# A change to a kernel

A Trainium2 kernel in raw Bass. Each change is traced through the code before it is run; then its result is given, and at the end why.

## The inputs

From the reference program:

~~~python
D_MODEL = 1024
BATCH = 1
SEQ = 512
DEPTH = 2
HEAD_DIM = 64
A_WIDTH = D_MODEL // 2
A_HEADS = A_WIDTH // HEAD_DIM
CHUNK = 128
B_WIDTH = D_MODEL // 2
CONV_WIDTH = 31
IN_WIDTH = 2 * A_WIDTH + 2 * B_WIDTH
ATTN_HEADS = D_MODEL // HEAD_DIM
DILATED_PATTERNS = ((128, 1), (512, 4), (2048, 16))
BLOCK = 128
ROPE_THETA = 10000.0
D_FF = 2816
FFN_CONV_WIDTH = 3
EPS = 1e-6
NEG = -1e30
NSA_Q_HEADS = 6
NSA_KV_HEADS = 2
NSA_HPG = NSA_Q_HEADS // NSA_KV_HEADS
NSA_WIDTH = NSA_Q_HEADS * HEAD_DIM
N_BRANCH = 3
NSA_KV_COLS = N_BRANCH * 2 * NSA_KV_HEADS * HEAD_DIM
CMP_BLOCK = 32
CMP_STRIDE = 16
CMP_HIDDEN = 64
SEL_BLOCK = 64
SEL_TOP_N = 16
WINDOW = 512
FORCE_SCORE = 1.0e4
GLA_HEADS = 6
GLA_DK = 32
GLA_DV = 64
GLA_WIDTH = GLA_HEADS * GLA_DV
GLA_GATE_RANK = 16
GLA_GATE_NORM = 16.0
GLA_CHUNK = 64
POOL_WINDOWS = (2, 4, 8, 16)
POOL_GROUPS = 4
POOL_GROUP = 64
POOL_WIDTH = POOL_GROUPS * POOL_GROUP
MIX_WIDTH = NSA_WIDTH + GLA_WIDTH + POOL_WIDTH
D_FF_2 = 4 * D_MODEL
def setup_inputs(seed=0):
    out = dict(first_inputs(seed))
    for name, value in second_inputs(seed + 1).items():
        if name != "x":
            out[name + "_2"] = value
    return out
def setup_inputs(seed=0):
    import zlib
    import numpy as np
    out = dict(_drawn_inputs(seed))
    spreads = {}
    factors = {'even_norm_g': 2.928,
     'even_b_in': 2.966,
     'even_v_ln_g': 8.0,
     'even_v_ln_b': 8.0,
     'even_b_s': 5.792,
     'even_conv_ln_g': 4.707,
     'even_conv_ln_b': 5.315,
     'odd_norm_g': 8.0,
     'ffn_norm_g': 2.909,
     'ffn_conv_b': 2.888,
     'cmp_pos_2': 22.687,
     'gla_b_gate_2': 8.0,
     'gla_norm_g_2': 23.32,
     'pool_scale_2': 22.406,
     'cmp_w1_2': 2.687}
    for name, (base, spread) in spreads.items():
        noise = np.random.default_rng([zlib.crc32(name.encode()), seed]).standard_normal(out[name].shape)
        drawn = base * np.exp(spread * noise) if base else spread * noise
        out[name] = jnp.asarray(drawn.astype(out[name].dtype))
    for name, factor in factors.items():
        out[name] = (out[name] * factor).astype(out[name].dtype)
    return out
~~~

## The kernel

This version passes the check below. Parts that the changes do not touch are left out, as marked.

~~~python
from contextlib import ExitStack
import numpy as np
import concourse.bass as bass
from concourse import mybir
F32 = mybir.dt.float32
F32R = mybir.dt.float32r
I32 = mybir.dt.int32
ALU = mybir.AluOpType
ACT = mybir.ActivationFunctionType
AX = mybir.AxisListType
P = 128
T = 512
TT = T // P
# ... lines 14 to 17 left out
HC = HALF // P
TAPS = 31
# ... lines 20 to 32 left out
GLA_CHUNK = 64
GLA_CHUNKS = T // GLA_CHUNK
DEPTH2 = 2
# ... lines 36 to 38 left out
ALPHA = float((2 * DEPTH2) ** 0.25)
# ... lines 40 to 44 left out
RANK = 16
# ... lines 46 to 48 left out
GATE_ROW = 32
# ... lines 50 to 67 left out
for _l in range(DEPTH2):
    VECS += [(f"gla_norm_g{_l}", 3), (f"pool_scale{_l}", 2), (f"ln1_g{_l}", DC), (f"ln1_b{_l}", DC),
             (f"ln2_g{_l}", DC), (f"ln2_b{_l}", DC)]
VEC_AT = {}
VEC_COLS = 0
for _n, _w in VECS:
# ... lines 74 to 80 stand in the diff
TAB_AT = {}
TAB_COLS = 0
for _n, _w in TABLES:
    TAB_AT[_n] = (TAB_COLS, _w)
    TAB_COLS += _w
TAB_EVEN = TAB_AT["swap2"][0]
# ... lines 87 to 92 left out
FIRST = 5
ADD = {n: 2 * HC + (FIRST + 1) * i for i, n in enumerate(f"ln{a}_{l}" for l in range(DEPTH2) for a in (1, 2))}
ORDER = (2, 3, 4, 5, 6, 7, 0, 1)
CENT = {n: 2 * HC + DC * i for i, n in enumerate(ADD)}
PART = {n: 1 + 2 * i for i, n in enumerate(ADD)}
NORM, _at = {}, 0
for _i, (_n, _w) in enumerate([("even", DC), ("v", HC), ("conv", HC), ("f0", DC), ("odd", DC), ("f1", DC), ("final", DC)]
# ... lines 100 to 105 stand in the diff
    _at += _w
H_FILL = {n: DC * i for i, n in enumerate(
    ["even", "even_out", "f0", "odd", "f1"] + [f"{a}{l}" for l in range(DEPTH2) for a in ("in", "out", "up")])}
XR = {n: DC * i for i, n in enumerate(
    ["f0", "odd", "f1", "final"] + [f"{a}{l}" for l in range(DEPTH2) for a in ("ln1_", "half", "ln2_")])}
def z_bank(s):
    return (s + (s >= Z_OG)) % 2
def make_tables():
    t = {}
# ... lines 115 to 120 stand in the diff
    for base in (0, HD):
        for d in range(half2):
            swap2[base + half2 + d, base + d] = -1.0
            swap2[base + d, base + half2 + d] = 1.0
    t["swap2"] = swap2
    pos = np.arange(T, dtype=np.float32)
    inv = (np.float32(10000.0) ** (-np.arange(half, dtype=np.float32) / np.float32(half))).astype(np.float32)
# ... lines 128 to 130 left out
    inv2 = (np.float32(500000.0) ** (-np.arange(half2, dtype=np.float32) * np.float32(2.0) / np.float32(16))).astype(np.float32)
    ang2 = (pos[None, :] * inv2[:, None]).astype(np.float32)
    cos2, sin2 = np.ones((HD, T)), np.zeros((HD, T))
# ... lines 134 to 136 left out
    same = (i[:, None] // GLA_CHUNK) == (i[None, :] // GLA_CHUNK)
    t["cumulate"] = same & (i[:, None] <= i[None, :])
    t["gla_mask"] = same & (i[:, None] <= i[None, :])
    t["head_mean"] = ((i[:, None] // HD) == (i[None, :] // HD)) / HD
    dist = P * (3 - np.arange(T)[None, :] // P) + i[:, None] - np.arange(T)[None, :] % P
# ... lines 142 to 145 left out
    token = P * np.arange(TT)[None, :, None] + i[:, None, None]
    last = CMP_STRIDE * np.arange(N_CMP)[None, None, :] + CMP_BLOCK - 1
    t["cmp_mask"] = np.where(last <= token, 0.0, BIG).reshape(P, TT * N_CMP)
    count, window = np.zeros((P, 2, POOL_PAD)), np.zeros((P, 2))
    for g, w in enumerate((2, 4, 8, 16)):
        rows = slice(HD * (g % 2), HD * (g % 2) + HD)
        count[rows, g // 2, :] = 1.0 / np.minimum(np.arange(POOL_PAD) + 1, w)
# ... lines 153 to 155 left out
    return np.concatenate([np.asarray(t[n], np.float32).reshape(P, w) for n, w in TABLES], axis=1)
def program(nc, wstream, xt, vecs, tables, spatial_w, spatial_b, gate_w, pool_w, cmp_w1, cmp_w2, cmp_p, out):
    with ExitStack() as ctx:
        def sb(name, shape, dt=F32, scope=ctx):
            return scope.enter_context(nc.sbuf_tensor(name, shape, dt))
        def sem(name):
            return ctx.enter_context(nc.semaphore(name))
        PS = ctx.enter_context(nc.psum_tensor("PS", [P, 8, T], F32))
        TAB = sb("TAB", [P, TAB_COLS])
        sb("FILL", [P, TAB_FILL])
        X = sb("X", [P, DC, T])
# ... lines 167 to 172 left out
        RSTD = sb("RSTD", [P, T])
        STD = sb("STD", [P, T])
        VEC = sb("VEC", [P, VEC_COLS])
        WARM = sb("WARM", [P, len(NORM)])
        def vec(name, j=0):
            return VEC[:, VEC_AT[name] + j:VEC_AT[name] + j + 1]
        def tab(name):
            at, w = TAB_AT[name]
            return TAB[:, at:at + w]
        with ExitStack() as even:
            NB = sb("NB", [P, DC, T], scope=even)
            CB = sb("CB", [P, HC, PAD + T], scope=even)
# ... lines 185 to 187 left out
            V = sb("V", [P, HC, T], scope=even)
# ... lines 189 to 194 left out
            RSTDV = sb("RSTDV", [P, T], scope=even)
        TAPD = Y[:].rearrange("p a b -> p (a b)")[:, 0:TAPS * P].rearrange("p (k m) -> p k m", m=P)
        with ExitStack() as ffn:
            sb("FILLF", [P, SCOPE_FILL], scope=ffn)
            NBF = sb("NBF", [P, DC, T], scope=ffn)
# ... lines 200 to 205 left out
        with ExitStack() as odd:
# ... lines 207 to 219 left out
            PB = sb("PB", [P, 2, 1280], scope=odd)
# ... lines 221 to 224 left out
        with ExitStack() as mixer:
# ... lines 226 to 251 left out
            PU = sb("PU", [P, 2, POOL_PAD + T], scope=mixer)
# ... lines 253 to 270 left out
        def keys_high(b, e, rows=slice(0, P)):
# ... lines 272 to 277 left out
        with ExitStack() as ffn2:
            sb("FILL2", [P, SCOPE_FILL], scope=ffn2)
            NB2 = sb("NB2", [P, DC, T], scope=ffn2)
# ... lines 281 to 293 left out
        y_done = sem("y_done")
        x_ready = sem("x_ready")
        h_hi = sem("h_hi")
        h_lo = sem("h_lo")
        n_sq = sem("n_sq")
        n_part = sem("n_part")
        n_sum = sem("n_sum")
# ... lines 301 to 306 stand in the diff
        e_z = sem("e_z")
        e_sig = sem("e_sig")
        e_glu = sem("e_glu")
        e_gelu = sem("e_gelu")
        e_conv = sem("e_conv")
        e_diag = sem("e_diag")
        e_conv3 = sem("e_conv3")
# ... lines 314 to 402 left out
        ROW_AT = {3: 0, 2: 512, 0: 896, 1: 1024}
# ... lines 404 to 409 left out
        def _(sp):
            def load_x(n):
                w = DC // X_PARTS
                sp.dma_start(X[:, n * w:(n + 1) * w, :], xt[:, n * w:(n + 1) * w, :]).then_inc(x_loaded[n], 16)
# ... lines 414 to 428 left out
            for n in range(DC):
                sp.wait_ge(x_new, DC * (2 * DEPTH2 - 1) + n + 1)
                sp.dma_start(out[:, n, :], X[:, n, :]).then_inc(out_stored, 16)
            sp.wait_ge(out_stored, 16 * DC)
        @block.gpsimd
        def _(pool):
# ... lines 435 to 439 left out
            for l in range(DEPTH2):
                pool.wait_ge(tile_done, L_IN[l])
                for dst, src in ((GW, gate_w), (PW, pool_w), (W2, cmp_w2), (CP, cmp_p), (W1, cmp_w1)):
                    pool.dma_start(dst[:], src[l]).then_inc(m_loaded, 16)
                pool.memset(PU[:, :, 0:POOL_PAD], 0.0)
                pool.memset(AT[:], 0.0).then_inc(m_zero, 1)
                for n in range(2):
# ... lines 447 to 449 left out
                    src, width = PU[:, n, :], 1
                    for dst in (PA, PD) if n == 0 else (PA, PD, PA, PD):
                        first = 2 * width - 1
                        pool.tensor_tensor(dst[:, first:], src[:, first:], src[:, first - width:POOL_PAD + T - width], ALU.add)
                        pool.drain()
                        src, width = dst, 2 * width
                    for half, win in ((0, PA), (1, PD)):
                        rows = slice(half * HD, (half + 1) * HD)
                        early = tab("inv_count")[rows, n * POOL_PAD:(n + 1) * POOL_PAD]
                        pool.tensor_tensor(win[rows, 0:POOL_PAD], win[rows, POOL_PAD:2 * POOL_PAD], early, ALU.mult)
                        pool.drain()
                        pool.tensor_scalar(win[rows, 2 * POOL_PAD:], win[rows, 2 * POOL_PAD:],
                                           tab("inv_window")[rows, n:n + 1], None, ALU.mult)
# ... lines 463 to 470 left out
        def _(act):
            def split_hi(i, c, first=False):
                b = c % 2
                act.wait_ge(w_loaded[b], 16 * (i + c // 2 + 1))
                if not first:
                    act.wait_ge(tile_done, 2 * i + c - 1)
                act.activation(WH[:, b, :], RAW[:, b, :], ACT.Copy).then_inc(w_hi, 1)
            def squares(buf, src, order, ready, base):
                for q, n in enumerate(order):
                    act.wait_ge(ready, base + q + 1)
                    act.activation(buf[:, n, :], src[:, n, :], ACT.Square).then_inc(n_sq, 1)
            def bring_root(nm):
                n = NORM[nm][1]
                act.activation(WARM[:, n:n + 1], tab("ones")[:, 0:1], ACT.Sqrt)
            def root(nm, bank, width):
# ... lines 486 to 492 stand in the diff
                    act.activation(HH[:, n, :], buf[:, n, :], ACT.Copy).then_inc(h_hi, 1)
            def fill_scaled(buf, gain, waits):
                for n in range(DC):
                    act.wait_ge(*waits[n])
                    act.activation(HH[:, n, :], X[:, n, :], ACT.Identity, scale=vec(gain, n)).then_inc(h_hi, 1)
                    act.activation(buf[:, n, :], X[:, n, :], ACT.Square).then_inc(n_sq, 1)
            def new_x(nm):
                return [(x_ready, XR[nm] + n + 1) for n in range(DC)]
            split_hi(0, 0, first=True)
            act.wait_ge(c_loaded, 32)
            bring_root("even")
            fill_scaled(NB, "even_norm_g", [(x_loaded[n * X_PARTS // DC], 16) for n in range(DC)])
            split_hi(0, 1, first=True)
            root("even", 2, D)
            for j in range(HC):
# ... lines 508 to 512 left out
                act.activation(SIG[:], ZE[:, 1, :], ACT.Sigmoid, bias=vec("even_b_in", 12 + j)).then_inc(e_sig, 1)
            def gelu(s):
                j = s - 2 * HC
                act.wait_ge(e_z, s + 1)
                dst = V[:, j, :] if j < HC else U[:, j - HC, :]
                act.activation(dst, ZE[:, s % 2, :], ACT.Gelu_apprx_tanh,
                               bias=vec("even_b_in", 4 + j if j < HC else j - HC)).then_inc(e_gelu, 1)
# ... lines 520 to 522 left out
            for j in range(HC):
# ... lines 524 to 526 left out
                for k in range(*DIAG_PARTS[j:j + 2]):
                    ins = act.activation(TAPD[:, k, :], tab("identity"), ACT.Identity,
                                         scale=vec("even_conv_w", (HC - 1) * TAPS + k))
                ins.then_inc(e_diag, 1)
            squares(NB, V, range(HC), n_cent, 0)
# ... lines 532 to 535 left out
            for n in range(HC):
                act.wait_ge(n_row, ROWS["v"] + n + 1)
                act.activation(V[:, n, :], NB[:, n, :], ACT.Identity, scale=vec("even_v_ln_g", n),
                               bias=vec("even_v_ln_b", n)).then_inc(e_vaff, 1)
# ... lines 540 to 548 left out
            act.activation(CONV[:, HC - 1, :], PS[:, 7, :], ACT.Identity, bias=vec("even_conv_b", HC - 1)).then_inc(e_kept3, 1)
            gelu(15)
            squares(NB, CONV, range(HC), n_cent, HC)
# ... lines 552 to 557 left out
            for n in range(HC):
                if n % 2 == 0:
                    split_hi(0, E_OUT + 2 + n // 2)
                act.wait_ge(n_row, ROWS["conv"] + n + 1)
                act.activation(Y[:, HC + n, :], NB[:, n, :], ACT.Silu, scale=vec("even_conv_ln_g", n),
                               bias=vec("even_conv_ln_b", n))
# ... lines 564 to 568 left out
            def conv_ffn(l):
# ... lines 570 to 575 left out
                def last_tap(i, b, first=False):
# ... lines 577 to 580 left out
                    act.activation(ACCS[:, b, :], ZF[:, b, :], ACT.Identity, scale=w[:, 2:3], bias=w[:, 3:4]).then_inc(f_acc, 1)
# ... lines 582 to 606 left out
            def exps(u, PB=PB, NEGMAX=NEGMAX, SUM=SUM):
                for q, i in enumerate(ROW_ORDER):
                    for e in range(2):
                        w = (i + 1) * P
                        act.wait_ge(at_max, 8 * u + 2 * q + e + 1)
                        row = PB[:, e, ROW_AT[i]:ROW_AT[i] + w]
                        act.activation(row, row, ACT.Exp, scale=-1.0, bias=NEGMAX[:, 4 * e + i:4 * e + i + 1],
                                       accum_out=SUM[:, 4 * e + i:4 * e + i + 1]).then_inc(at_exp, 1)
            def keep_pt(u, PT=PT):
                for e in range(2):
                    for part, cols in enumerate((slice(0, T), slice(T, 1280))):
                        act.wait_ge(at_pt, 4 * u + 2 * e + part + 1)
                        act.activation(PT[:, e, cols], head_banks(e)[:, cols], ACT.Copy).then_inc(at_ptc, 1)
# ... lines 620 to 688 left out
            def layer_norm(nm, fill):
# ... lines 690 to 692 left out
                bias = nm.replace("_", "_b")
                for n in range(DC):
                    act.wait_ge(n_row, ROWS[nm] + n + 1)
                    if fill is not None:
                        act.activation(HH[:, n, :], NB2[:, n, :], ACT.Identity, bias=vec(bias, n)).then_inc(h_hi, 1)
                    act.activation(X[:, n, :], NB2[:, n, :], ACT.Identity, bias=vec(bias, n)).then_inc(x_new, 1)
            def mix_layer(l):
# ... lines 700 to 734 left out
                def gate_logs():
# ... lines 736 to 741 left out
                    act.activation(LS[:], LS[:], ACT.Ln, bias=1.0).then_inc(g_soft, 1)
# ... lines 743 to 756 left out
                def inverse():
                    act.wait_ge(g_q, l + 1)
                    act.activation(GA[:], BC[:], ACT.Exp, scale=-1.0).then_inc(g_inv, 1)
# ... lines 760 to 770 left out
                def cmp_exp(jj):
                    act.wait_ge(c_sm, 2 * (NSA_PAIRS * l + jj) + 2)
                    act.activation(PC[:], PC[:], ACT.Exp, scale=-1.0).then_inc(c_x, 1)
# ... lines 774 to 795 left out
                def gla_root(n):
                    act.wait_ge(g_ms, 3 * l + n + 1)
                    act.wait_ge(g_ki, l + 1)
                    act.activation(SD[n], PS[:, 4, :], ACT.Sqrt, bias=tab("eps")[:, 0:1]).then_inc(g_sd, 1)
# ... lines 800 to 905 left out
            def square_ffn(l):
                for half in range(2):
# ... lines 908 to 916 left out
                    last = l == DEPTH2 - 1 and half == 1
# ... lines 918 to 920 left out
            for l in range(DEPTH2):
# ... lines 922 to 924 left out
                layer_norm(f"ln2_{l}", None if l == DEPTH2 - 1 else H_FILL[f"in{l + 1}"])
        @block.tensor
        def _(pe):
            def project(i, c, bank=None):
                b = c % 2
                bank = b if bank is None else bank
                pe.wait_ge(w_lo, 2 * i + c + 1)
                for k in range(DC):
                    w = slice(k * P, (k + 1) * P)
                    pe.matmul(PS[:, bank, :], WH[:, b, w], HH[:, k, :], start=(k == 0), stop=False)
                    pe.matmul(PS[:, bank, :], WH[:, b, w], HL[:, k, :], start=False, stop=False)
                    last = pe.matmul(PS[:, bank, :], WL[:, b, w], HH[:, k, :], start=False, stop=(k == DC - 1))
                    if k == DC - 1:
                        last.then_inc(tile_done, 1)
            def add_rows(i, c, rh, rl, first, final, frees=None, order=ORDER):
                b = c % 2
                pe.wait_ge(w_lo, 2 * i + c + 1)
                for n in order if first else range(DC):
                    if frees and n in frees:
                        pe.wait_ge(*frees[n])
                    w = slice(n * P, (n + 1) * P)
                    pe.matmul(PS[:, n, :], WH[:, b, w], rh, start=first, stop=False)
                    pe.matmul(PS[:, n, :], WH[:, b, w], rl, start=False, stop=False)
                    last = pe.matmul(PS[:, n, :], WL[:, b, w], rh, start=False, stop=final)
                    if final and n != DC - 1:
                        last.then_inc(y_done, 1)
                last.then_inc(tile_done, 1)
            def sum_rows(buf, bank, waits, done, part=None):
                for q, (n, *wait) in enumerate(waits):
                    pe.wait_ge(*wait)
                    pe.matmul(PS[:, bank, :], tab("ones"), buf[:, n, :], start=(q == 0),
                              stop=(part is None and q == len(waits) - 1)).then_inc(done, 1)
                if part:
                    pe.wait_ge(*part)
                    pe.matmul(PS[:, bank, :], tab("ones"), MU[:], start=False, stop=True).then_inc(done, 1)
            def sum_squares(buf, n, bank, nm, final, ready=None):
                pe.wait_ge(*(ready or (n_sq, NORM[nm][0] + n + 1)))
# ... lines 962 to 967 stand in the diff
                for step in range(DC + behind):
                    for b in range(tiles):
                        k = step - b * behind
                        if not 0 <= k < DC:
                            continue
                        w = slice(k * P, (k + 1) * P)
# ... lines 974 to 979 left out
                    if buf and step >= behind:
                        sum_squares(buf, step - behind, 2, nm, step == DC + 1)
            pe.wait_ge(c_loaded, 32)
            first_tiles(0, H_FILL["even"], 1, NB, "even")
# ... lines 984 to 993 left out
                    last = pe.matmul(PS[:, 7, :], TAPD[:, k, :], CB[:, HC - 1, k:k + T], start=(k == 0), stop=(k == TAPS - 1))
                    if k == TAPS - 1:
                        last.then_inc(e_conv3, 1)
            for s in range(1, 12):
                tile(s)
            taps(0)
# ... lines 1000 to 1006 stand in the diff
            for t in range(TT):
                for n in range(HC):
                    pe.wait_ge(e_vaff, n + 1)
                    last = pe.transpose(PS[:, 2 + t, n * P:(n + 1) * P], V[:, n, t * P:(t + 1) * P], tab("identity"))
                last.then_inc(e_vt, 1)
            taps(2)
# ... lines 1013 to 1023 left out
            for n in range(HC):
                sum_squares(NB, n, 7, "conv", n == HC - 1)
            frees = {n: (e_y, n - 1) for n in (3, 4, 5)} | {7: (n_std, NORM["conv"][1] + 1), 0: (e_z, 16)}
# ... lines 1027 to 1030 left out
            def conv_ffn(l):
                base = F_UP[l] // 2
                first_tiles(base, H_FILL[f"f{l}"], 1, NBF, f"f{l}")
# ... lines 1034 to 1054 left out
            def scores(short, full, frees):
                for i in ROW_ORDER:
                    w = (i + 1) * P
                    for e in range(2):
                        bank = 2 + 3 * e + ROW_AT[i] // T
                        if i and bank in frees:
                            pe.wait_ge(*frees[bank])
                        short(head_banks(e)[:, ROW_AT[i]:ROW_AT[i] + w], e, slice(i * P, w), slice(0, w), i > 0)
                for i in ROW_ORDER:
                    w = (i + 1) * P
                    for e in range(2):
                        last = full(head_banks(e)[:, ROW_AT[i]:ROW_AT[i] + w], e, slice(i * P, w), slice(0, w), i != 2)
# ... lines 1067 to 1087 left out
            def turn_v(j):
                pe.wait_ge(o_v, j + 1)
                for t in range(TT):
                    last = pe.transpose(PS[:, 4 + 3 * (t // 2), T // 2 + (t % 2) * P:T // 2 + (t % 2 + 1) * P],
                                        VRAW[:, t * P:(t + 1) * P], tab("identity"))
                last.then_inc(o_turn, 1)
            def pair_scores(j):
                def short(out, e, qs, ks, start):
                    own = slice(e * HD, (e + 1) * HD)
# ... lines 1097 to 1134 left out
            for t in range(TT):
                last = pe.transpose(PS[:, 0, t * P:(t + 1) * P], VRAW[:, t * P:(t + 1) * P], tab("identity"))
            last.then_inc(o_turn, 1)
            pe.wait_ge(o_vt, PAIRS)
            values(PAIRS - 1, VT)
            for k in range(DC):
                pe.wait_ge(o_lo, k + 1)
                if k == 0:
                    pe.wait_ge(o_lo, DC)
                add_rows(0, O_OUT + k, OH[:, k, :], OL[:, k, :], k == 0, k == DC - 1)
# ... lines 1145 to 1157 stand in the diff
                    if s == Z_OG:
                        kept(s - 1)
                    elif s == Z_OG + 1:
                        pe.wait_ge(v_kept, 2 * l + 2)
                    elif s >= 2:
                        kept(s - 2)
# ... lines 1164 to 1168 left out
                def gate_logits():
                    kept(Z_GATE)
                    for t in range(TT):
                        last = pe.transpose(PS[:, 6, t * P:(t + 1) * P], ZT[:, Z_GATE, t * P:(t + 1) * P], tab("identity"))
# ... lines 1173 to 1178 left out
                def cumulate():
                    pe.wait_ge(g_ls, l + 1)
                    for a in range(2):
                        for t in range(TT):
                            last = pe.matmul(PS[0:GK, 4 + a, t * P:(t + 1) * P], LS[:, t, a * GK:(a + 1) * GK], tab("cumulate"),
                                             start=True, stop=True)
                    last.then_inc(g_cum, 1)
                def swap(q):
# ... lines 1187 to 1189 left out
                    pe.matmul(PS[:, SWAPS[q][1], :], tab("swap2"), ZT[:, SWAPS[q][0], :], start=True, stop=True)\
                      .then_inc(r_swap, 1)
                def hidden(kv):
                    pe.wait_ge(c_tb, 2 * l + kv + 1)
                    for t in range(CMP_BLOCK):
                        for g in range(2):
                            rows = slice(g * HD, (g + 1) * HD)
# ... lines 1197 to 1199 left out
                def turn_values(b):
                    kept((Z_VS, Z_VW)[b])
                    for t in range(TT):
                        last = pe.transpose(PS[:, (3, 1)[b], t * P:(t + 1) * P], ZT[:, (Z_VS, Z_VW)[b], t * P:(t + 1) * P],
                                            tab("identity"))
# ... lines 1205 to 1211 left out
                def cmp_scores(jj):
                    pe.wait_ge(c_kept, l + 1)
                    pe.wait_ge(r_done, 6 * l + 3 + jj)
                    for i in range(TT):
                        for e in range(2):
                            rows = slice(e * HD, (e + 1) * HD)
# ... lines 1218 to 1280 left out
                def within(n):
# ... lines 1282 to 1285 left out
                    for t in range(TT):
                        cols = slice(t * P, (t + 1) * P)
# ... lines 1288 to 1293 left out
                def gla_values(n):
# ... lines 1295 to 1303 left out
                    for c in range(1, GLA_CHUNKS):
                        cols = slice(c * GLA_CHUNK, (c + 1) * GLA_CHUNK)
# ... lines 1306 to 1311 left out
                def gla_squares(n):
# ... lines 1313 to 1315 left out
                    pe.matmul(PS[:, 4, :], tab("head_mean"), ZT[:, SQ[n], :], start=True, stop=True).then_inc(g_ms, 1)
# ... lines 1317 to 1432 left out
            for l in range(DEPTH2):
# ... lines 1434 to 1438 left out
        def _(dve):
# ... lines 1440 to 1443 left out
            def mean(bank, width, ready, count):
                dve.wait_ge(ready, count)
                dve.tensor_scalar(MU[:], PS[:, bank, :], 1.0 / width, None, ALU.mult)
                dve.drain()
            def squares_part(buf, first, nm):
                for n in range(first + 1, DC):
                    dve.wait_ge(n_sq, NORM[nm][0] + n + 1)
                    ins = dve.tensor_tensor(buf[:, first, :], buf[:, first, :], buf[:, n, :], ALU.add)
                    if n < DC - 1:
                        dve.drain()
                ins.then_inc(n_part, 1)
            def centre(buf, order):
                for n in order:
                    dve.tensor_tensor(buf[:, n, :], buf[:, n, :], MU[:], ALU.subtract).then_inc(n_cent, 1)
            def spread(nm, rstd=RSTD):
# ... lines 1459 to 1468 stand in the diff
            def low(buf, n, fill):
                dve.wait_ge(h_hi, fill + n + 1)
                dve.tensor_tensor(HL[:, n, :], buf[:, n, :], HH[:, n, :].bitcast(F32), ALU.subtract).then_inc(h_lo, 1)
            def low_scaled(n, gain, fill):
                dve.wait_ge(h_hi, fill + n + 1)
                dve.scalar_tensor_tensor(HL[:, n, :], X[:, n, :], vec(gain, n), HH[:, n, :].bitcast(F32), ALU.mult,
                                         ALU.subtract).then_inc(h_lo, 1)
            def add_out(out_no, last_slot, scale=None, gain=None, fill=None):
                for n in range(DC):
# ... lines 1478 to 1481 left out
                    if scale is None:
                        dve.tensor_tensor(X[:, n, :], X[:, n, :], PS[:, n, :], ALU.add).then_inc(x_ready, 1)
                    else:
                        dve.scalar_tensor_tensor(X[:, n, :], X[:, n, :], scale, PS[:, n, :], ALU.mult, ALU.add)\
                           .then_inc(x_ready, 1)
                    if gain and n:
                        low_scaled(n - 1, gain, fill)
                if gain:
                    low_scaled(DC - 1, gain, fill)
# ... lines 1491 to 1495 left out
            spread("even")
            def normed(s):
# ... lines 1498 to 1502 left out
                dve.tensor_tensor(ZE[:, s % 2, :], PS[:, s % 2, :], RSTD[:], ALU.mult).then_inc(e_z, 1)
            def glu(j):
# ... lines 1505 to 1507 left out
                dve.scalar_tensor_tensor(CB[:, j, PAD:], ZE[:, 0, :], vec("even_b_in", 8 + j), SIG[:], ALU.add, ALU.mult)\
                   .then_inc(e_glu, 1)
            def tap(n, k, before):
                src = CB[:, n, k:k + T]
                w = vec("even_conv_w", n * TAPS + k)
                if k == 0:
                    ins = dve.tensor_scalar(CONV[:, n, :], src, w, vec("even_conv_b", n), ALU.mult, ALU.add)
                else:
                    dve.wait_ge(e_conv, before)
                    ins = dve.scalar_tensor_tensor(CONV[:, n, :], src, w, CONV[:, n, :], ALU.mult, ALU.add)
                ins.then_inc(e_conv, 1)
            def two_chunks(first, last):
                for k in range(first, last):
                    for n in range(2):
                        tap(n, k, 2 * k + n - 1)
            def third_chunk(first, last):
                for k in range(first, last):
# ... lines 1525 to 1528 left out
            def mix_y(n):
                dve.wait_ge(e_mix, n + 1)
                dve.tensor_tensor(MIX[:, n % 2, :].rearrange("p (a b) -> p a b", a=TT),
                                  PS[:, 2 + n, :].rearrange("p (a b) -> p a b", a=TT),
                                  BS[:, n:n + 1, :].to_broadcast([P, TT, P]), ALU.add)
                dve.drain()
                dve.wait_ge(e_gelu, HC + n + 1)
                dve.tensor_tensor(Y[:, n, :], MIX[:, n % 2, :], U[:, n, :], ALU.mult).then_inc(e_y, 1)
# ... lines 1537 to 1540 left out
                    glu(s // 2)
                taps = (0, 0, 0, 0, 3, 2, 2, 2, 2, 3, 2, 3)[s]
                two_chunks(done, done + taps)
                done += taps
            two_chunks(done, done + 6)
            mean(2, HALF, n_add, HC)
            centre(V, range(HC))
# ... lines 1548 to 1556 stand in the diff
            third_chunk(0, 22)
            step(15)
            third_chunk(22, TAPS)
            dve.wait_ge(s_loaded, 32)
            mean(6, HALF, n_add, 2 * HC)
            centre(CONV, range(HC))
            mix_y(0)
# ... lines 1564 to 1570 left out
            spread("conv", RSTDV)
            for n in range(HC):
                dve.tensor_tensor(NB[:, n, :], CONV[:, n, :], RSTDV[:], ALU.mult).then_inc(n_row, 1)
# ... lines 1574 to 1580 left out
            add_out(0, E_OUT + DC - 1, gain="ffn_norm_g0", fill=H_FILL["f0"])
            def conv_ffn(l, out_no, gain, fill):
# ... lines 1583 to 1585 left out
                spread(f"f{l}")
                def normed(i, b, first=False):
                    if not first:
                        dve.wait_ge(f_conv, 2 * FC * l + 2 * i + b - 1)
                    dve.wait_ge(tile_done, 2 * (base + i) + b + 1)
                    dve.tensor_tensor(ZF[:, b, :], PS[:, b, :], RSTD[:], ALU.mult).then_inc(f_z, 1)
                def taps(i, b):
                    w = VEC[:, bass.ds(VEC_AT[cv] + 8 * i + 4 * b, 4)]
                    dve.wait_ge(f_acc, 2 * FC * l + 2 * i + b + 1)
                    for back in (1, 2):
                        acc = ACCS[:, b, back:T]
                        ins = dve.scalar_tensor_tensor(acc, ZF[:, b, 0:T - back], w[:, 2 - back:3 - back], acc, ALU.mult, ALU.add)
# ... lines 1598 to 1600 left out
                def gated(i, first=False):
                    if not first:
# ... lines 1603 to 1605 left out
                    dve.tensor_tensor(MID[:], SG[:], ACCS[:, 1, :], ALU.mult).then_inc(f_mid, 1)
# ... lines 1607 to 1610 left out
                for b in range(2):
                    normed(0, b, first=True)
                    split_lo(base, b + 2)
                    taps(0, b)
                def pair(i, first=False):
                    normed(i, 0)
                    split_lo(base + i, 2)
                    gated(i - 1, first)
# ... lines 1619 to 1635 left out
            def maxima(u, mask, PB=PB, NEGMAX=NEGMAX, SUM=SUM):
                for q, i in enumerate(ROW_ORDER):
                    for e in range(2):
                        w = (i + 1) * P
                        row = slice(ROW_AT[i], ROW_AT[i] + w)
# ... lines 1641 to 1645 left out
            def divide(u, gates=None, PB=PB, SUM=SUM, RCP=RCP):
                for e in range(2):
# ... lines 1648 to 1653 left out
                    for i in range(TT):
                        row = PB[:, e, ROW_AT[i]:ROW_AT[i] + (i + 1) * P]
# ... lines 1656 to 1658 left out
            def rope(dst, side, j, c):
                dve.wait_ge(o_raw, 2 * j + side + 1)
                dve.tensor_tensor(dst, PS[:, c % 2, :], COSR, ALU.mult).then_inc(o_cos, 1)
                dve.tensor_tensor(RT[:, side, :], RT[:, side, :], SINR, ALU.mult)
                dve.drain()
                dve.tensor_tensor(dst, dst, RT[:, side, :], ALU.add).then_inc(o_rope, 1)
            def low_q(j):
                dve.wait_ge(o_high, 2 * j + 2)
                for e in range(2):
                    own, other = slice(e * HD, (e + 1) * HD), slice((1 - e) * HD, (2 - e) * HD)
                    ins = dve.scalar_tensor_tensor(QS[other, e, :], QR[own, :], -SCORE_SCALE, QS[own, e, :].bitcast(F32),
                                                   ALU.mult, ALU.subtract)
                ins.then_inc(o_low, 1)
            def low_k(j):
                dve.wait_ge(o_high, 2 * j + 1)
                for e in range(2):
                    own = slice(e * HD, (e + 1) * HD)
                    ins = dve.tensor_tensor(KL[own, :], KR[own, :], KS[own, e, :].bitcast(F32), ALU.subtract)
                ins.then_inc(o_low, 1)
            def normed_v(m, c, b):
                dve.wait_ge(tile_done, O_QKV + 6 * m + c + 1)
                dve.tensor_tensor(VRAW[:], PS[:, b, :], RSTD[:], ALU.mult).then_inc(o_v, 1)
# ... lines 1681 to 1686 left out
            spread("odd")
            dve.tensor_tensor(COSR, tab("cos"), RSTD[:], ALU.mult)
            dve.tensor_tensor(SINR, tab("sin"), RSTD[:], ALU.mult)
# ... lines 1690 to 1717 left out
            divide(PAIRS - 1)
            normed_v(0, 3 * PAIRS - 1, 1)
            heads_low(PAIRS - 1)
            for k in range(DC):
                split_lo(0, O_OUT + k + 1)
            add_out(2, O_OUT + DC - 1, gain="ffn_norm_g1", fill=H_FILL["f1"])
# ... lines 1724 to 1730 stand in the diff
                    dve.wait_ge(x_ready, XR[nm] + n + 1)
                    if n > FIRST + 1:
                        dve.drain()
                    ins = dve.tensor_tensor(MU[:], X[:, FIRST, :] if n == FIRST + 1 else MU[:], X[:, n, :], ALU.add)
                ins.then_inc(n_part, 1)
                if slot:
                    split_lo(0, slot)
# ... lines 1738 to 1748 stand in the diff
                        dve.scalar_tensor_tensor(HL[:, n - 1, :], NB2[:, n - 1, :], vec(bias, n - 1), HH[:, n - 1, :].bitcast(F32),
                                                 ALU.add, ALU.subtract).then_inc(h_lo, 1)
            def mix_layer(l):
                z0 = L_IN[l]
                def lo(s):
                    split_lo(0, z0 + s)
# ... lines 1755 to 1762 left out
                def from_end():
                    dve.wait_ge(g_grow, l + 1)
                    for a in range(2):
                        bc = chunked(BC[:])[:, a]
                        ends = bc[:, :, GLA_CHUNK - 1:GLA_CHUNK].to_broadcast([GK, GLA_CHUNKS, GLA_CHUNK])
                        ins = dve.tensor_tensor(chunked(GB[:])[:, a], ends, bc, ALU.subtract)
                    ins.then_inc(g_diff, 1)
                def decay_queries():
                    kept(Z_GQ + 1)
                    q = ZT[0:GK, Z_GQ:Z_GQ + 2, :]
                    dve.scalar_tensor_tensor(q, q, GLA_DK ** -0.5, GA[:], ALU.mult, ALU.mult).then_inc(g_q, 1)
                def decay_keys():
                    kept(Z_GK + 1)
                    dve.wait_ge(g_end, l + 1)
                    dve.tensor_tensor(GB[:], ZT[0:GK, Z_GK:Z_GK + 2, :], GB[:], ALU.mult).then_inc(g_ke, 1)
                def inverse_keys():
                    dve.wait_ge(g_inv, l + 1)
                    k = ZT[0:GK, Z_GK:Z_GK + 2, :]
                    dve.tensor_tensor(k, k, GA[:], ALU.mult).then_inc(g_ki, 1)
                def turn(q):
                    dve.wait_ge(r_swap, 6 * l + q + 1)
                    z = ZT[:, SWAPS[q][0], :]
                    dve.tensor_tensor(z, z, tab("cos2"), ALU.mult)
                    dve.tensor_tensor(MU[:], PS[:, SWAPS[q][1], :], tab("sin2"), ALU.mult)
# ... lines 1787 to 1789 left out
                def low_queries(jj):
                    dve.wait_ge(k_high, 5 * l + 2 + jj)
                    for e in range(2):
                        own, other = slice(e * HD, (e + 1) * HD), slice((1 - e) * HD, (2 - e) * HD)
# ... lines 1794 to 1796 left out
                def low_keys(b):
                    dve.wait_ge(k_own, 2 * l + b + 1)
                    for e in range(2):
                        own = slice(e * HD, (e + 1) * HD)
# ... lines 1801 to 1832 left out
                def cmp_divide(jj):
# ... lines 1834 to 1846 left out
                    dve.tensor_tensor(PC[:], PC[:], share, ALU.mult).then_inc(c_p, 1)
# ... lines 1848 to 1899 left out
                def gla_gate(n):
                    dve.wait_ge(g_sil, l + 1)
                    o = ZT[:, Z_GV + n, :]
                    dve.tensor_tensor(o, o, ZT[:, Z_OG + n, :], ALU.mult).then_inc(g_y, 1)
# ... lines 1904 to 1984 left out
            def square_ffn(l):
                for half in range(2):
                    up = L_IN[l] + Z_TILES + DC + half * 2 * F2H
                    done = F2C * l + F2H * half
                    with dve.Fori(0, F2H // 2) as i:
                        for b in range(2):
                            dve.wait_ge(q_relu, done + 2 * i + b + 1)
                            dve.tensor_tensor(SB[:, b, :], RB[:, b, :], RB[:, b, :], ALU.mult).then_inc(q_sq, 1)
# ... lines 1993 to 2018 left out
def lay_out(a):
# ... lines 2020 to 2025 left out
        both = np.stack([up[:, :FF].reshape(D, FC, P), up[:, FF:].reshape(D, FC, P)], 2).reshape(D, 2 * FF)
# ... lines 2027 to 2031 left out
    for l in range(DEPTH2):
        w = a["w_in_2"][l]
        at = np.cumsum([0, 384, 768, 18, 192, 192, 384, 16, 384, 256])
        q, kv, gates, gq, gk, gv, rank, og, pu = (w[:, at[n]:at[n + 1]] for n in range(9))
        none = np.zeros((D, P), np.float32)
        first = np.concatenate([rank, none[:, :GATE_ROW - RANK], gates, none[:, :P - GATE_ROW - gates.shape[1]]], 1)
# ... lines 2038 to 2041 left out
        cols = np.concatenate([first, kv[:, 0], kv[:, 1], pu, *threes, gv, kv[:, 2], kv[:, 3], *head, kv[:, 4], kv[:, 5], og], 1)
# ... lines 2043 to 2092 left out
~~~

## The check

Each version is built for the chip and then run in the instruction-level simulator with its race detector on. The run must end, and the outputs must be finite and agree with the reference within bounds. A version can fail by a data race, a semaphore race, a deadlock, NaN or inf, wrong values, a read of memory that it has not written, or a refusal by the build. The simulator fills memory that was never written with NaN and refuses most reads of bytes that still belong to an earlier tile. The race detector takes semaphore waits and drains, with what follows from them, as order. Queue order serves between TensorE's matmuls and transposes, except in the row-tile case below; on another engine it does not order a compute instruction's write after an earlier compute instruction's read, whatever the distance. It also counts as data races, when nothing orders them, two engines on one PSUM bank and 32-partition quadrant, reads included; two matmuls from different row tiles of one tiling mode into one bank and quadrant; and two Pool instructions in which different Q7 cores both read or both write the same 16 partitions, the cores being counted from each operand's start partition. A wait on an engine's compute instruction covers its earlier compute instructions. Most reads of SBUF or PSUM bytes last written under another tensor's name are refused, padding included.

## Change 1, to the kernel above

~~~diff
--- before.py
+++ after.py
@@ -74,7 +74,7 @@
     VEC_AT[_n] = VEC_COLS
     VEC_COLS += _w
 VEC_EVEN = VEC_AT["odd_norm_g"]
-TABLES = [("identity", P), ("ones", P), ("eps", 2), ("swap2", P), ("cumulate", P), ("head_mean", P),
+TABLES = [("identity", P), ("ones", P), ("eps", 2), ("pick", TT), ("swap2", P), ("cumulate", P), ("head_mean", P),
           ("dilated", T), ("causal", T), ("cos", T), ("sin", T), ("cos2", T), ("sin2", T),
           ("cmp_mask", TT * N_CMP), ("inv_count", 2 * POOL_PAD),
           ("inv_window", 2), ("bias_row", 1), ("gla_mask", P)]
@@ -100,6 +100,8 @@
                               + [(f"ln{a}_{l}", DC) for l in range(DEPTH2) for a in (1, 2)]):
     NORM[_n] = (_at, _i)
     _at += _w
+WIDE = {n: i + 1 for i, n in enumerate(["v", "final"] + [f"ln{a}_{l}" for l in range(DEPTH2) for a in (1, 2)])}
+QUARTER = 32
 ROWS, _at = {}, 0
 for _n, _w in [("v", HC), ("conv", HC), ("final", DC)] + [(f"ln{a}_{l}", DC) for l in range(DEPTH2) for a in (1, 2)]:
     ROWS[_n] = _at
@@ -115,6 +117,7 @@
     i = np.arange(P)
     t["identity"] = np.eye(P)
     t["ones"] = np.ones((P, P))
+    t["pick"] = i[:, None] == QUARTER * np.arange(TT)[None, :]
     t["eps"] = np.tile([EPS, LN_EPS], (P, 1))
     swap2 = np.zeros((P, P))
     half, half2 = HD // 2, 8
@@ -301,6 +304,8 @@
         n_add = sem("n_add")
         n_cent = sem("n_cent")
         n_std = sem("n_std")
+        n_inv = sem("n_inv")
+        n_wide = sem("n_wide")
         n_row = sem("n_row")
         e_pad = sem("e_pad")
         e_mask = sem("e_mask")
@@ -486,7 +491,8 @@
                 n = NORM[nm][1]
                 eps = tab("eps")[:, 1:2] if nm.startswith("ln") else tab("eps")[:, 0:1]
                 act.wait_ge(n_sum, n + 1)
-                act.activation(STD[:], PS[:, bank, :], ACT.Sqrt, scale=1.0 / width, bias=eps).then_inc(n_std, 1)
+                cols = slice(0, P if nm in WIDE else T)
+                act.activation(STD[:, cols], PS[:, bank, cols], ACT.Sqrt, scale=1.0 / width, bias=eps).then_inc(n_std, 1)
             def rows_hi(buf, base):
                 for n in range(DC):
                     act.wait_ge(n_row, base + n + 1)
@@ -962,6 +968,19 @@
                 last = pe.matmul(PS[:, bank, :], tab("ones"), buf[:, n, :], start=(n == 0), stop=final)
                 if final:
                     last.then_inc(n_sum, 1)
+            def sum_quarters(src, bank, ready, first, final):
+                pe.wait_ge(*ready)
+                for q in range(TT):
+                    last = pe.matmul(PS[q * QUARTER:(q + 1) * QUARTER, bank, 0:P], tab("ones")[:, 0:QUARTER],
+                                     src[:, q * P:(q + 1) * P], start=first, stop=final)
+                if final:
+                    last.then_inc(n_sum, 1)
+            def widen(nm, bank):
+                pe.wait_ge(n_inv, WIDE[nm])
+                for q in range(TT):
+                    pick = tab("pick")[:, q:q + 1].to_broadcast([P, P])
+                    last = pe.matmul(PS[:, bank, q * P:(q + 1) * P], pick, STD[:, P:2 * P], start=True, stop=True)
+                last.then_inc(n_wide, 1)
             def first_tiles(i, fill, tiles, buf=None, nm=None):
                 pe.wait_ge(w_lo, 2 * i + tiles)
                 behind = DC // 2 if tiles == 2 else 2 if buf else 0
@@ -1000,7 +1019,8 @@
             sum_rows(V, 2, [(n, e_gelu, n + 1) for n in range(HC)], n_add)
             tile(12)
             for n in range(HC):
-                sum_squares(NB, n, 3, "v", n == HC - 1)
+                sum_quarters(NB[:, n, :], 3, (n_sq, NORM["v"][0] + n + 1), n == 0, n == HC - 1)
+            widen("v", 4)
             tile(13)
             taps(1)
             tile(14)
@@ -1145,13 +1165,15 @@
             conv_ffn(1)
             pe.wait_ge(x_ready, XR["final"] + 3)
             for n in range(FIRST):
-                sum_squares(NBF, n, 2, "final", False)
-            sum_squares(NBF, FIRST, 2, "final", True, (n_part, 1))
+                sum_quarters(NBF[:, n, :], 2, (n_sq, NORM["final"][0] + n + 1), n == 0, False)
+            sum_quarters(NBF[:, FIRST, :], 2, (n_part, 1), False, True)
+            widen("final", 3)
             def layer_norm(nm):
                 sum_rows(X, 0, [(n, x_ready, XR[nm] + n + 1) for n in range(FIRST)], n_add, (n_part, PART[nm] + 1))
                 for n in range(FIRST):
-                    sum_squares(NB2, n, 3, nm, False)
-                sum_squares(NB2, FIRST, 3, nm, True, (n_part, PART[nm] + 2))
+                    sum_quarters(NB2[:, n, :], 3, (n_sq, NORM[nm][0] + n + 1), n == 0, False)
+                sum_quarters(NB2[:, FIRST, :], 3, (n_part, PART[nm] + 2), False, True)
+                widen(nm, 2)
             def mix_layer(l):
                 z0 = L_IN[l]
                 def tile(s):
@@ -1459,10 +1481,14 @@
                 dve.wait_ge(n_std, NORM[nm][1] + 1)
                 dve.reciprocal(rstd[:], STD[:])
                 dve.drain()
+            def spread_wide(nm):
+                dve.wait_ge(n_std, NORM[nm][1] + 1)
+                dve.reciprocal(STD[:, P:2 * P], STD[:, 0:P]).then_inc(n_inv, 1)
+                dve.wait_ge(n_wide, WIDE[nm])
             def rows(buf, src, gain, fill):
                 for n in range(DC + 1):
                     if n < DC:
-                        dve.scalar_tensor_tensor(buf[:, n, :], src[:, n, :], vec(gain, n), RSTD[:], ALU.mult, ALU.mult)\
+                        dve.scalar_tensor_tensor(buf[:, n, :], src[:, n, :], vec(gain, n), PS[:, 3, :], ALU.mult, ALU.mult)\
                            .then_inc(n_row, 1)
                     if n:
                         low(buf, n - 1, fill)
@@ -1548,9 +1574,9 @@
             two_chunks(done + 6, done + 7)
             step(12)
             two_chunks(done + 7, done + 9)
-            spread("v", RSTDV)
+            spread_wide("v")
             for n in range(HC):
-                dve.tensor_tensor(NB[:, n, :], V[:, n, :], RSTDV[:], ALU.mult).then_inc(n_row, 1)
+                dve.tensor_tensor(NB[:, n, :], V[:, n, :], PS[:, 4, :], ALU.mult).then_inc(n_row, 1)
             step(13)
             two_chunks(done + 9, TAPS)
             step(14)
@@ -1724,7 +1750,7 @@
             conv_ffn(1, 3, None, None)
             squares_part(NBF, FIRST, "final")
             split_lo(0, L_IN[0] + 1)
-            spread("final")
+            spread_wide("final")
             rows(X, X, "final_norm_g", H_FILL["in0"])
             def layer_norm(nm, fill, slot=None):
                 for n in range(FIRST + 1, DC):
@@ -1738,11 +1764,11 @@
                 mean(0, D, n_add, ADD[nm] + FIRST + 1)
                 centre(X, range(DC))
                 squares_part(NB2, FIRST, nm)
-                spread(nm)
+                spread_wide(nm)
                 gain, bias = nm.replace("_", "_g"), nm.replace("_", "_b")
                 for n in range(DC + 1):
                     if n < DC:
-                        dve.scalar_tensor_tensor(NB2[:, n, :], X[:, n, :], vec(gain, n), RSTD[:], ALU.mult, ALU.mult)\
+                        dve.scalar_tensor_tensor(NB2[:, n, :], X[:, n, :], vec(gain, n), PS[:, 2, :], ALU.mult, ALU.mult)\
                            .then_inc(n_row, 1)
                     if n and fill is not None:
                         dve.wait_ge(h_hi, fill + n)
~~~

### Trace

1. The hunks in order.
- `TABLES` gains `("pick", TT)`, 4 columns before `swap2`; later offsets move by 4.
- `WIDE` maps v→1, final→2, ln1_0→3, ln2_0→4, ln1_1→5, ln2_1→6; `QUARTER = 32`.
- `t["pick"][p, q]` is 1 where p = 32q.
- New semaphores `n_inv`, `n_wide`.
- `root`: for wide norms the Sqrt covers columns 0:128 of the bank and of `STD`.
- New TensorE helpers `sum_quarters` (four matmuls into 32-partition slices, columns 0:128) and `widen` (four matmuls, stationary `pick` broadcast, moving `STD[:, 128:256]`).
- "v": `sum_quarters` into bank 3, `widen("v", 4)` before `tile(13)`.
- "final": sums into bank 2, `widen("final", 3)`.
- `layer_norm`: sums into bank 3, `widen(nm, 2)`.
- New `spread_wide` on VectorE: reciprocal into `STD[:, 128:256]`, increments `n_inv`, waits on `n_wide`.
- `rows` reads `PS[:, 3, :]`; the "v" rows read `PS[:, 4, :]`; `layer_norm` reads `PS[:, 2, :]`.

2. Table. `TAB_EVEN = TAB_AT["swap2"][0]` moves from 258 to 262, so `pick` (columns 258:262) falls in the early part. TensorE starts with `pe.wait_ge(c_loaded, 32)`. The lines that load `TAB` are left out.

3. Values. In `sum_quarters`, q = 0 writes partitions 0:32 with sums for tokens 0:128, and q = 3 writes partitions 96:128 with tokens 384:512. All 128 partitions × 128 columns are written, which is what `root` reads. In `widen`, out[m, c] = Σ_k pick[k, q]·STD[k, 128+c] = STD[32q, 128+c], the inverse root of token 128q+c, placed at column 128q+c. Token order matches the old `RSTD`.

4. Does a `start=True` clear another group's bits? The Trainium skill, "PSUM — Partial Sum Buffer", states that the first matmul clears written-bits for the bank only on the quadrants it writes, and that column tiles may share a bank. The four q groups lie in four quadrants and all use contraction rows 0:128, so none is a different row tile. In `widen` each `start=True` clears bits over the whole bank but leaves data; each matmul is `start=True, stop=True`, so nothing accumulates. For "final", n = 0 starts, n = 1..4 add, and `FIRST` = 5 stops: one start per quadrant.

5. Operands. Outputs start at partitions 0, 32, 64, 96, and the stationary operand has 32 columns, matching. `pick.to_broadcast([P, P])` steps one row in dim 0 and 0 along the free dim; the Trainium skill does not say whether a stationary operand may have step 0, so this stays an open build risk. Each changed VectorE instruction has one PSUM tensor input; `vec(gain, n)` is a pointer scalar in SBUF. `STD[:, 128:256]` is written under the name `STD` by the reciprocal before `widen`, through `n_inv`.

6. Counts. Both engines meet the wide norms in the order v, final, ln1_0, ln2_0, ln1_1, ln2_1, each adding 1 to `n_inv` and 1 to `n_wide`; the waits are 1, 2, …, 6. `n_sum` still rises once per norm, on the q = 3 matmul of the final call, and matmuls complete in program order, so the earlier three are covered.

7. Can `widen("v", 4)` deadlock? TensorE now stops before `tile(13)` until `n_inv` ≥ 1. VectorE reaches `spread_wide("v")` after `step(12)`, and `tile(12)` is issued before the sums; `step(13)` comes after. The ScalarE lines between `squares(NB, V, …)` and `root("v", …)` (532 to 535) are left out. On the printed lines no cycle forms.

8. Write-after-read on `STD`. The next `root` overwrites `STD`, which `widen` reads on TensorE. That `root` waits on `n_sum` from a later matmul, which covers the earlier `widen`; `widen` followed `n_inv`, so the reciprocal's read of `STD[:, 0:P]` is covered too. "conv" is not in `WIDE`, keeps the full-width path, and is ordered the same way.

9. Bank 4 for "v". Later writer: the transposes into `PS[:, 2 + t, …]`; t = 2 is bank 4. They wait `e_vaff` ≥ n+1, and at t = 0 the loop already reaches `e_vaff` ≥ 4, which follows `act.wait_ge(n_row, ROWS["v"] + n + 1)` for n = 3, the last read of bank 4. Closed. No printed line uses bank 4 earlier.

10. Bank 3 for "final". Earlier reader: `add_out` reads `PS[:, 3, :]` on VectorE before `spread_wide`, covered by the wait on `n_inv`. Later writers in `mix_layer` follow the first projection tiles, which need `HL` from `low(buf, 7, fill)`, issued after all eight reads.

11. Bank 2 for `layer_norm` with a fill. The later writer must follow the eight reads. For ln1_0, ln2_0, ln1_1 the next TensorE work consumes `HL`, produced with `h_lo` after the reads: `HL[:, n-1]` is written on trip n, and `HL[:, 7]` on trip 8, after the read for n = 7. A tile that finishes k = 7 is thus ordered after every read; the `h_lo` waits of `first_tiles` (974 to 979) are left out. Its tiles use b = 0, 1, and its bank-2 `sum_squares` needs `buf`, passed among the printed calls only in "even" and `conv_ffn`. `add_rows` writes bank 2 first in `ORDER`, but only after up-projection tiles. For ln2_1 (`fill` None) no TensorE work follows.

12. Another engine on bank 2 or 3 at the same time? In `layer_norm`, ScalarE's `root` reads bank 3 before `n_std`, which precedes the reciprocal, `widen` and the VectorE reads of bank 2. For "final", `root` reads bank 2 while nothing else touches it; `widen` writes bank 3 afterwards. For ln1, bank 2 was read earlier by `add_out` on VectorE, covered through `n_inv`. Any ScalarE read of bank 2 inside `mix_layer` is in omitted lines, and precedes ScalarE's own `root`, whose `n_std` increment covers it.

13. The removed `dve.drain()`. `spread` drained VectorE after the reciprocal; `spread_wide` does not. What did the drain order? In `layer_norm`, `squares_part` writes `NB2[:, 5]` and reads `NB2[:, 5..7]`, and the rows then overwrite `NB2[:, n]`; `centre` writes `X`, then read. VectorE now waits on `n_wide`, which follows `n_inv` from its own reciprocal, and a wait on a compute instruction covers the engine's earlier compute instructions. TensorE's reads of `NB2` precede `widen`. For "v", `centre(V, …)` and the TensorE reads of `NB` are covered by the same chain. `rows(X, X, …)` overwrites `X` after ScalarE's squares, covered by `n_sq` → `n_sum` → `n_std`.

14. Stale `RSTD`. It is no longer rewritten for final and ln. The printed readers (`normed`, `normed_v`, `COSR`, `SINR`) each follow their own `spread`. `RSTDV` is now first written by `spread("conv", RSTDV)`, before its read on the next line.

15. Weighing. No printed line shows a race, a wrong count or a wrong value. The riskiest new access is the VectorE read of `PS[:, 4, :]` between `widen` and the transposes, closed by `dve.wait_ge(n_wide, WIDE[nm])` before and `pe.wait_ge(e_vaff, n + 1)` after. What stays open is a build refusal of the step-0 stationary operand, then a cycle or bank conflict in omitted lines. The forecast is a pass.

Verdict before the run: it passes the check (chance of passing: 66 in 100).

### Result

The version passed the check. It also gave the right result on a Trainium2 chip.

## Why change 1 passed

A near version failed with a data race:

~~~text
PsumBankConflict: PSUM bank conflict (core 0): PE WRITE(PS) and the earlier PE WRITE(PS) both use PSUM bank 4, partitions 0-31, and nothing orders them: the earlier instruction is PE instruction #351 and engine PE is only synchronized with PE instructions through #350. PSUM collision: two Tensor Engine matmuls from different row tiles (stationary operands at SBUF partitions 0 and 32, tiling mode 32x128) write the same PSUM bank quadrant (partitions 0-127 and 0-127) without ordering. The PE array runs different row tiles of one tiling mode concurrently; on trn2 this is NRT error 1004 (PSUM_COLLISION) at 4 or more fp32 columns per matmul and silently wrong sums at 1-2 columns.
[cut]
~~~

From that version to this one:

~~~diff
--- before.py
+++ after.py
@@ -75,5 +75,5 @@
     VEC_COLS += _w
 VEC_EVEN = VEC_AT["odd_norm_g"]
-TABLES = [("identity", P), ("ones", P), ("eps", 2), ("swap2", P), ("cumulate", P), ("head_mean", P),
+TABLES = [("identity", P), ("ones", P), ("eps", 2), ("pick", TT), ("swap2", P), ("cumulate", P), ("head_mean", P),
           ("dilated", T), ("causal", T), ("cos", T), ("sin", T), ("cos2", T), ("sin2", T),
           ("cmp_mask", TT * N_CMP), ("inv_count", 2 * POOL_PAD),
@@ -118,4 +118,5 @@
     t["identity"] = np.eye(P)
     t["ones"] = np.ones((P, P))
+    t["pick"] = i[:, None] == QUARTER * np.arange(TT)[None, :]
     t["eps"] = np.tile([EPS, LN_EPS], (P, 1))
     swap2 = np.zeros((P, P))
@@ -978,6 +979,6 @@
                 pe.wait_ge(n_inv, WIDE[nm])
                 for q in range(TT):
-                    row = slice(q * QUARTER, q * QUARTER + 1)
-                    last = pe.matmul(PS[:, bank, q * P:(q + 1) * P], tab("ones")[row, :], STD[row, P:2 * P], start=True, stop=True)
+                    pick = tab("pick")[:, q:q + 1].to_broadcast([P, P])
+                    last = pe.matmul(PS[:, bank, q * P:(q + 1) * P], pick, STD[:, P:2 * P], start=True, stop=True)
                 last.then_inc(n_wide, 1)
             def first_tiles(i, fill, tiles, buf=None, nm=None):
~~~

The fragile place is `widen`, which puts four matmuls into one PSUM bank, each over all 128 partitions and its own 128 columns. The deciding rule is in the message and in the Trainium skill, "PSUM — Partial Sum Buffer": matmuls from different row tiles of one tiling mode may not write the same bank and quadrant without synchronisation, and queue order does not supply it.

The near version read `tab("ones")[row, :]` and `STD[row, P:2 * P]` with `row` starting at `q * QUARTER`, that is partitions 0, 32, 64 and 96: four row tiles, with no wait between them. The message names bank 4, stationary operands at partitions 0 and 32, and mode 32x128. The two versions differ only in `widen` and its table, and only `widen("v", 4)` uses bank 4, so these are its q = 0 and q = 1.

The passing lines are `pick = tab("pick")[:, q:q + 1].to_broadcast([P, P])` with moving operand `STD[:, P:2 * P]`. Both operands start at partition 0 and span 128 rows, so there is one row tile and queue order holds. The 0/1 column, 1 only at partition 32q, selects the same row. `sum_quarters` also contracts over partitions 0:128, and its four outputs lie in different quadrants. The near version on a chip: not run.

The trace in hindsight. Step 8 is loose: the next `root` after a `widen` overwrites the columns 128:256 that `widen` reads only where it is the full-width `root` of "conv"; a wide norm's `root` writes columns 0:128, and the next writer of 128:256 is the next reciprocal, which follows the wait on `n_wide`. Steps 3 and 4 carried the forecast: correct token order, and safe written-bits. Step 4 tested row tiles only for `sum_quarters` ("all use contraction rows 0:128"); for `widen` it checked only written-bits, though step 3's sum over k spans all 128 rows. Step 15 therefore named the VectorE read of `PS[:, 4, :]` as riskiest, whereas the near version broke among `widen`'s own matmuls. Steps 2, 7, 11 and 12 rested on left-out lines, and step 9 covered only printed users of bank 4. The result settles step 5's doubt: the step-0 stationary operand built and gave right values on the chip. The check found no cycle or bank conflict in the omitted lines.

To carry over. When a change issues several matmuls into one PSUM bank and quadrant with no wait between them, list the start partition of each matmul's stationary and moving operands; within one tiling mode, different starts mean different row tiles, which queue order does not order.
